# A change to a kernel

A Trainium2 kernel in raw Bass. Each change is traced through the code before it is run; then its result is given, and at the end why.

## The inputs

From the reference program:

~~~python
D_MODEL = 1024
BATCH = 1
SEQ = 256
DEPTH = 1
DEC_BATCH = 8
DEC_SEQ = 1
PAST_LEN = 2048
PAGE_SIZE = 128
C_CONF = D_MODEL
CONF_GROUPS = 16
K_CONF = 31
D_INNER = D_MODEL
SSM_HEAD_DIM = 64
N_SSM_HEADS = D_INNER // SSM_HEAD_DIM
N_SSM_GROUPS = 4
D_STATE = 128
K_SSM = 4
CHUNK = 128
CONV_DIM = D_INNER + 2 * N_SSM_GROUPS * D_STATE
D_MIX = C_CONF + D_INNER
IN_COLS = 2 * C_CONF + D_INNER + CONV_DIM + N_SSM_HEADS
N_EXPERT_GROUPS = 4
EXPERTS_PER_GROUP = 4
N_EXPERTS = N_EXPERT_GROUPS * EXPERTS_PER_GROUP
TOP_K = 2
D_FF_EXPERT = D_MODEL // 2
PLE_DIM = 256
EPS = 1e-6
kernel_name = 'hybrid_conv_ssd_hmoe_step'
~~~

The reference program's inputs, by name, type and shape:

~~~text
x_prompt: float32 [1, 256, 1024]
x_sample: float32 [8, 1, 1024]
p_prompt: float32 [1, 1, 256, 256]
p_sample: float32 [1, 8, 1, 256]
state_conf_conv: float32 [1, 8, 30, 1024]
state_ssm_conv: float32 [1, 8, 3, 2048]
state_ssm: float32 [1, 8, 16, 64, 128]
g_mix: float32 [1, 1024]
w_in: float32 [1, 1024, 5136]
conf_dw_w: float32 [1, 31, 1024]
conf_dw_b: float32 [1, 1024]
conf_ln_g: float32 [1, 1024]
conf_ln_b: float32 [1, 1024]
ssm_conv_w: float32 [1, 4, 2048]
ssm_conv_b: float32 [1, 2048]
dt_bias: float32 [1, 16]
a_log: float32 [1, 16]
d_skip: float32 [1, 16]
ssm_norm_g: float32 [1, 1024]
w_out: float32 [1, 2048, 1024]
g_ffn: float32 [1, 1024]
w_rg: float32 [1, 1024, 4]
b_rg: float32 [1, 4]
w_re: float32 [1, 1024, 16]
b_re: float32 [1, 16]
w_gate_e: float32 [1, 16, 1024, 512]
w_up_e: float32 [1, 16, 1024, 512]
w_down_e: float32 [1, 16, 512, 1024]
g_ple: float32 [1, 1024]
w_ple_gate: float32 [1, 1024, 1024]
w_ple: float32 [1, 256, 1024]
g_final: float32 [1024]
~~~

## The kernel

This version passes the check below. Parts that the changes do not touch are left out, as marked.

~~~python
from contextlib import ExitStack
import numpy as np
import concourse.bass as bass
from concourse import mybir
ALU = mybir.AluOpType
ACT = mybir.ActivationFunctionType
AX = mybir.AxisListType
F32 = mybir.dt.float32
I32 = mybir.dt.int32
P = 128
D = 1024
KD = D // P
NPR = 256
NSM = 8
T = NPR + NSM
KC = 31
KS = 4
NH = 16
HD = 64
NG = 4
NX = 16
Q = 128
NE = 16
CAP = 64
MAXQ = -(-T // CAP)
PAIRS = NE // 2
FF = 512
EPS = 1e-6
SLOT = 2048
MIXR = 4
MOER = 12
NWIN = 20
NWOUT = 8
MOE_SLOT = [9, 8, 4, 5, 6, 7, 10, 11, 0, 1, 2, 3]
W_IN_ORDER = [(kind, i) for g in range(4) for kind, i in (("g", g), ("x", 2 * g), ("x", 2 * g + 1))] + \
             [("g", g) for g in range(4, 8)] + [("z", i) for i in range(4)]
NEARLY = 12
AT = {ki: n for n, ki in enumerate(W_IN_ORDER)}
TOK = [(0, 128), (128, 128), (256, 8)]
PRM = {}
_at = 0
# ... lines 42 to 45 left out
NPRM = _at
def build(nc, xT, pT, w_in, w_dt, w_out, w_moe, w_router, b_router, w_pleg, w_ple, params, hparams,
          conf_s, ssm_s, state_s, yT, conf_p_out, ssm_p_out, h_p_out, conf_s_out, ssm_s_out, h_s_out):
    with ExitStack() as ctx:
        def sb(name, shape, dt=F32):
            return ctx.enter_context(nc.sbuf_tensor(name, shape, dt))
        def sem(name):
            return ctx.enter_context(nc.semaphore(name))
# ... lines 54 to 57 left out
        ident = sb("ident", [P, P])
        mean_k = sb("mean_k", [P, P])
        mean_g = sb("mean_g", [P, P])
        causal_w = sb("causal", [P, P + NSM])
        causal = causal_w[:, 0:P]
        ones_r = causal_w[0:NSM, NSM:]
        eps = sb("eps", [P, 1])
        glu = sb("glu", [P, KD, KC - 1 + NPR])
        cat = sb("cat", [P, 2 * KD, T])
        xraw = sb("xraw", [P, NX, KS - 1 + NPR])
        xraw_s = sb("xraw_s", [P, NX, KS, NSM])
        xbc = sb("xbc", [P, NX, T])
        btok = sb("btok", [P, 2, NG, P])
        hst = sb("hst", [P, D])
        cbm = sb("cbm", [P, 2, NG, P])
        mexp = sb("mexp", [P, 2, 4, P])
# ... lines 74 to 79 left out
        hs = sb("hs", [NH, 6, T])
        htok = sb("htok", [P, 6, NH])
        chd = sb("chd", [P, KD, 16])
        dtx = sb("dtx", [P, KD, NSM])
        wdt = sb("wdt", [P, KD, NH])
        scratch = ring[:, MIXR:MOER, :].rearrange("p a b -> p (a b)")
        state = scratch[:, 0:8192].rearrange("p (j b n) -> p j b n", j=KD, b=NSM)
        bdiag = scratch[:, 8192:9216].rearrange("p (b n) -> p b n", b=NSM)
        cdiag = scratch[:, 9216:10240].rearrange("p (b n) -> p b n", b=NSM)
        glu_s = scratch[:, 10240:12224].rearrange("p (j k b) -> p j k b", j=KD, k=KC)
        zs = scratch[:, 12288:12288 + KD * T].rearrange("p (j n) -> p j n", j=KD)
        x0 = xraw[:, :, :].rearrange("p a b -> p (a b)")
        xdt = x0[:, 0:2 * D].rearrange("p (c n) -> p c n", c=2)
        xdec = x0[:, 2 * D:4 * D].rearrange("p (c n) -> p c n", c=2)
        bc_s = x0[:, 0:D]
        dtx_s = mexp[:, :, :, :].rearrange("p a b c -> p (a b c)")
        ddiag = [cbm[:, :, :, :].rearrange("p c g n -> p (c g) n"), btok[:, :, :, :].rearrange("p c g n -> p (c g) n")]
        a0 = xbc[:, :, :].rearrange("p a b -> p (a b)")
        utok = a0[:, 0:3 * D].rearrange("p (t n) -> p t n", t=3)
        sel = a0[:, 3072:3456].rearrange("p (t n) -> p t n", t=3)
# ... lines 100 to 109 left out
        before = c0[:, 896:1024]
        ones = c0[:, 1024:1152]
        r0 = mexp[:, :, :, :].rearrange("p a b c -> p (a b c)")
        def small(at, n):
            return r0[:, at:at + 3 * n].rearrange("p (t n) -> p t n", t=3)
# ... lines 115 to 129 left out
        ps = ctx.enter_context(nc.psum_tensor("ps", [P, 8, 512], F32))
        XT = [2, 3, 5, 6]
        BC = [4, 7]
        SC = [7, 2]
        def par(name, i=0, n=None):
            a, w = PRM[name]
            return prm[:, a + i:a + i + (1 if n is None else n)]
        in_x, in_prm, in_h, in_dt, in_cs, in_ss, in_st, in_wr, in_p = [sem("in_" + n) for n in
            ("x", "prm", "hparams", "wdt", "conf_s", "ssm_s", "state", "router", "ple")]
        consts = sem("consts")
# ... lines 140 to 152 left out
        conv_s_done = sem("conv_s_done")
        xconv_done = sem("xconv_done")
        xbc_ready = sem("xbc_ready")
# ... lines 156 to 168 left out
        xtok_ready = sem("xtok_ready")
# ... lines 170 to 174 left out
        dif_ready = sem("dif_ready")
        exp_ready = sem("exp_ready")
        ea_ready = sem("ea_ready")
# ... lines 178 to 180 left out
        st_ready = sem("st_ready")
        y_ready = sem("y_ready")
        hp_done = sem("hp_done")
        chd_psum = sem("chd_psum")
        chd_ready = sem("chd_ready")
        dtx_ready = sem("dtx_ready")
        ddiag_ready = sem("ddiag_ready")
        toks_psum = sem("toks_psum")
        toks_ready = sem("toks_ready")
        diag_ready = sem("diag_ready")
        cdiag_ready = sem("cdiag_ready")
        outer_psum = sem("outer_psum")
        cbc_psum = sem("cbc_psum")
        snew_ready = sem("snew_ready")
        ttr_done = sem("ttr_done")
        y_s_ready = sem("y_s_ready")
        ycat_ready = sem("ycat_ready")
# ... lines 198 to 203 left out
        out_conf_p, out_ssm_p, out_h_p, out_conf_s, out_ssm_s, out_h_s, out_y = [sem("out_" + n) for n in
            ("conf_p", "ssm_p", "h_p", "conf_s", "ssm_s", "h_s", "y")]
# ... lines 206 to 240 left out
        def _(sp):
            def read(n):
                if n < NWIN:
                    sp.wait_ge(proj_ready, 2 * n + 2)
                else:
                    sp.wait_ge(o_psum, n - NWIN + 1)
            for n in range(NWIN + NWOUT):
                if n >= MIXR:
                    read(n - MIXR)
                src = w_in[n] if n < NWIN else w_out[n - NWIN]
                sp.dma_start(ring[:, n % MIXR, :], src).then_inc(mix_loaded[n % MIXR], 16)
            last_user = {n % MIXR: n for n in range(NWIN + NWOUT)}
            for j in range(MOER):
                s = MOE_SLOT[j]
                if s < MIXR:
                    read(last_user[s])
                elif s >= 10:
                    sp.wait_ge(ycat_ready, 1)
                elif s == 9:
                    sp.wait_ge(out_conf_s, 16)
                    sp.wait_ge(conv_s_done, KD)
                elif s == 8:
                    sp.wait_ge(outer_psum, KD)
                else:
                    sp.wait_ge(out_h_s, 16 * KD)
                    sp.wait_ge(y_s_ready, KD)
                sp.dma_start(ring[:, s, :], w_moe[0, j]).then_inc(moe_loaded[j], 16)
            with sp.Fori(1, PAIRS) as pair:
                for j in range(MOER):
                    sp.wait_ge(moe_used[j], pair)
                    sp.dma_start(ring[:, MOE_SLOT[j], :], w_moe[pair, j]).then_inc(moe_loaded[j], 16)
            sp.wait_ge(routes, 1)
            end = sp.value_load(nsteps[0:1, 0:1], min_val=PAIRS, max_val=PAIRS * MAXQ)
            with sp.If(end > PAIRS):
# ... lines 275 to 279 left out
            for i in range(5):
                sp.wait_ge(moe_used[i], end)
                sp.dma_start(ring[:, MOE_SLOT[i], :], w_pleg[i] if i < 4 else w_ple).then_inc(ple_loaded, 16)
            sp.wait_ge(out_y, 16 * KD)
            for s, n in ((out_conf_p, 1), (out_ssm_p, 1), (out_h_p, 1), (out_conf_s, 1), (out_ssm_s, 1), (out_h_s, KD)):
                sp.wait_ge(s, 16 * n)
        @block.gpsimd
        def _(pool):
            g = nc.gpsimd
            g.memset(ident[:, :], 0.0)
            g.memset(mean_k[:, :], 1.0 / D)
            g.memset(mean_g[:, :], 1.0 / 256)
            g.memset(causal_w[:, :], 1.0)
            g.memset(eps[:, :], EPS)
            g.memset(glu[:, :, 0:KC - 1], 0.0)
            g.memset(xraw[:, :, 0:KS - 1], 0.0).then_inc(pool_self, 1)
            pool.wait_ge(pool_self, 1)
            g.affine_select(out=ident[:, :], in_=ident[:, :], compare_op=ALU.not_equal, fill=1.0, base=0,
                            pattern=[[-1, P]], channel_multiplier=1)
            g.affine_select(out=causal_w[:, :], in_=causal_w[:, :], compare_op=ALU.is_ge, fill=0.0, base=0,
                            pattern=[[1, P + NSM]], channel_multiplier=-1).then_inc(consts, 1)
            pool.dma_start(glu_s[:, :, 0:KC - 1, :], conf_s).then_inc(in_cs, 16)
            pool.dma_start(xraw_s[:, :, 0:KS - 1, :], ssm_s).then_inc(in_ss, 16)
            pool.dma_start(state, state_s).then_inc(in_st, 16)
            def decode(i):
                gr = i // 2
                if i % 2 == 0:
                    if gr:
                        pool.wait_ge(cbc_psum, gr)
                        pool.wait_ge(outer_psum, i)
                    for off, dst, done in ((NG * P, cdiag, cdiag_ready), (0, bdiag, diag_ready)):
                        g.affine_select(out=dst[0:NSM], in_=bc_s[0:NSM, off + gr * P:off + (gr + 1) * P].unsqueeze(1)
                                        .to_broadcast([NSM, NSM, P]), compare_op=ALU.is_equal, fill=0.0, base=0,
                                        pattern=[[-1, NSM], [0, P]], channel_multiplier=1).then_inc(done, 1)
                if i >= 2:
                    pool.wait_ge(outer_psum, i - 1)
                g.affine_select(out=ddiag[i % 2], in_=chd[:, i, 8:16].unsqueeze(2).to_broadcast([P, NSM, P]),
                                compare_op=ALU.is_equal, fill=0.0, base=0, pattern=[[0, NSM], [-1, P]],
                                channel_multiplier=1).then_inc(ddiag_ready, 1)
            pool.wait_ge(in_cs, 16)
            for j in range(KD):
                pool.wait_ge(proj_evac, 2 * AT["g", j] + 2)
                g.tensor_tensor(glu[:, j, KC - 1:], asg[:, 0, j % 2, 0:NPR], asg[:, 1, j % 2, 0:NPR], ALU.mult)
                g.tensor_tensor(glu_s[:, j, KC - 1, :], asg[:, 0, j % 2, NPR:T], asg[:, 1, j % 2, NPR:T],
                                ALU.mult).then_inc(glu_ready, 1)
                if j == 3:
                    pool.wait_ge(proj_evac, 2 * NEARLY)
                    pool.dma_start(ssm_p_out, xraw[:, :, NPR:]).then_inc(out_ssm_p, 16)
                    pool.wait_ge(in_ss, 16)
                    pool.dma_start(ssm_s_out, xraw_s[:, :, 1:, :]).then_inc(out_ssm_s, 16)
            pool.wait_ge(glu_ready, KD)
            pool.dma_start(conf_p_out, glu[:, :, NPR:]).then_inc(out_conf_p, 16)
            pool.dma_start(conf_s_out, glu_s[:, :, 1:, :]).then_inc(out_conf_s, 16)
            pool.wait_ge(hp_done, NG)
            pool.dma_start(h_p_out, hst[:, :]).then_inc(out_h_p, 16)
            pool.wait_ge(toks_ready, 1)
            decode(0)
            for j in range(KD):
                if j + 1 < KD:
                    decode(j + 1)
                pool.wait_ge(snew_ready, j + 1)
                pool.dma_start(h_s_out[:, j], state[:, j]).then_inc(out_h_s, 16)
            pool.wait_ge(m_out_ready, KD)
            pool.wait_ge(out_conf_p, 16)
            pool.dma_start(wr, w_router).then_inc(in_wr, 16)
            pool.dma_start(br, b_router).then_inc(in_wr, 16)
            g.memset(ones, 1.0)
            g.memset(before, 1.0)
# ... lines 348 to 358 left out
        def _(act):
            a = nc.scalar
            n_self = [0]
            def link(ins):
                n_self[0] += 1
                ins.then_inc(act_self, 1)
                act.wait_ge(act_self, n_self[0])
# ... lines 366 to 371 left out
            def inv_root(i, bank, wait_sem, out_sem, n=1):
                act.wait_ge(wait_sem, i)
                act.wait_ge(consts, 1)
                link(a.activation(lnv[:, 0:n, :], ps[:, bank:bank + n, 0:T], ACT.Ln, bias=eps[:, 0:1]))
                a.activation(ps[:, bank:bank + n, 0:T], lnv[:, 0:n, :], ACT.Exp, scale=-0.5).then_inc(out_sem, 1)
                act.wait_ge(out_sem, i)
# ... lines 378 to 386 left out
            def evacuate(s):
                kind, i = W_IN_ORDER[s]
                if kind == "g" and i >= 2:
                    act.wait_ge(glu_ready, i - 1)
                for q in range(2):
                    n = 2 * s + q
                    bank = n % 4 if s < NEARLY else n % 2
                    act.wait_ge(proj_ready, n + 1)
                    if kind == "g":
                        ins = a.activation(asg[:, q, i % 2, :], ps[:, bank, 0:T], ACT.Sigmoid if q else ACT.Copy)
                    elif kind == "x":
                        a.activation(xraw[:, 2 * i + q, KS - 1:], ps[:, bank, 0:NPR], ACT.Copy)
                        ins = a.activation(xraw_s[:, 2 * i + q, KS - 1, :], ps[:, bank, NPR:T], ACT.Copy)
                    else:
                        ins = a.activation(zs[:, 2 * i + q, :], ps[:, bank, 0:T], ACT.Silu)
                    ins.then_inc(proj_evac, 1)
            act.wait_ge(pool_self, 1)
            for s in range(NEARLY):
                evacuate(s)
                if s == 5:
                    act.wait_ge(dt_dve, 1)
                    for c in range(2):
                        a.activation(hs[:, 4, c * Q:(c + 1) * Q], hs[:, 3, c * Q:(c + 1) * Q], ACT.Exp, scale=-1.0,
                                     bias=hs[:, 3, (c + 1) * Q - 1:(c + 1) * Q])
                    a.activation(hs[:, 4, NPR:T], hs[:, 5, NPR:T], ACT.Exp).then_inc(dt_act, 1)
            def exp_of(i):
                act.wait_ge(dif_ready, i + 1)
                a.activation(mexp[:, i % 2, :, :], mexp[:, i % 2, :, :], ACT.Exp).then_inc(exp_ready, 1)
            def exp_carry(i):
                if i > NG:
                    act.wait_ge(y_psum, i)
                a.activation(ea[:, :, :], ps[:, BC[i % 2], :].rearrange("p (r n) -> p r n", r=4), ACT.Exp)\
                    .then_inc(ea_ready, 1)
            def new_state(i):
                act.wait_ge(outer_psum, i + 1)
                a.activation(state[:, i].rearrange("p (a b) n -> p a (b n)", a=2), ps[:, 5:7, :], ACT.Copy)\
                    .then_inc(snew_ready, 1)
            evacuate(NEARLY)
            evacuate(NEARLY + 1)
            for m in range(0, NX, 2):
                act.wait_ge(xconv_done, m // 2 + 1)
                a.activation(xbc[:, m:m + 2, 0:NPR], xbc[:, m:m + 2, 0:NPR], ACT.Silu).then_inc(xbc_ready, 1)
            act.wait_ge(xconv_done, NX // 2 + 1)
            a.activation(xbc[:, :, NPR:T], xbc[:, :, NPR:T], ACT.Silu).then_inc(xbc_ready, 1)
            for c in range(2):
                act.wait_ge(btok_psum, c + 1)
# ... lines 433 to 435 left out
            for i in range(2 * NG):
                if i + 1 < 2 * NG:
                    exp_of(i + 1)
                    if i + 1 >= NG:
                        exp_carry(i + 1)
                if i % 2 == 0:
                    evacuate(NEARLY + 2 + i // 2)
            for i in range(KD):
                new_state(i)
                if i in (1, 4):
                    evacuate(18 if i == 1 else 19)
            act.wait_ge(ln_xc, 1)
            act.wait_ge(out_conf_p, 16)
            a.activation(glu[:, :, 0:T], cat[:, 0:8, :], ACT.Square).then_inc(ln_sq, 1)
# ... lines 450 to 497 left out
        def _(pe):
            mm = nc.tensor.matmul
            tr = nc.tensor.transpose
            def mean_of(x, bank, w, n0=0, n=KD):
                for k in range(n):
                    ins = mm(ps[:, bank, 0:T], w[:, :], x[:, n0 + k, 0:T], start=(k == 0), stop=(k == n - 1))
                return ins
# ... lines 505 to 512 left out
            def project(s):
                pe.wait_ge(mix_loaded[s % MIXR], 16 * (s // MIXR + 1))
                wv = ring[:, s % MIXR, :].rearrange("p (k n) -> p k n", k=KD)
                for q in range(2):
                    n = 2 * s + q
                    if n >= 4:
                        pe.wait_ge(proj_evac, n - 3 if s <= NEARLY else n - 1)
                    for k in range(KD):
                        ins = mm(ps[:, n % (4 if s < NEARLY else 2), 0:T], wv[:, k, q * P:(q + 1) * P], u[:, k, :],
                                 start=(k == 0), stop=(k == KD - 1))
                    ins.then_inc(proj_ready, 1)
            def spread(i):
                c, gr = divmod(i, NG)
                if i < 2:
                    pe.wait_ge(btok_ready, i + 1)
                else:
                    pe.wait_ge(dif_ready, i - 1)
                    if i - 2 >= NG:
                        pe.wait_ge(ea_ready, i - 2 - NG + 1)
                for r in range(4):
                    hd = 4 * gr + r
                    ins = mm(ps[:, BC[i % 2], r * P:(r + 1) * P], ident[0:NH, hd:hd + 1].to_broadcast([NH, P]),
                             hs[:, 3, c * Q:(c + 1) * Q], start=True, stop=True)
                ins.then_inc(bc_psum, 1)
            def item(i):
# ... lines 538 to 552 left out
                        mm(o, hst[:, hd * HD:(hd + 1) * HD], ea[:, r, :], start=False, stop=True)
                mm(ps[:, bank, 256:512], btok[:, c, gr, :], xdec[:, c, gr * 256:(gr + 1) * 256],
                   start=True, stop=True).then_inc(y_psum, 1)
            def decode_rows():
                pe.wait_ge(ea_ready, NG)
                pe.wait_ge(dif_ready, 2 * NG)
                for hd in range(NH):
                    j, q = hd // 2, HD * (hd % 2)
                    ins = mm(ps[q:q + HD, 4, 16 * j:16 * j + 16], ident[0:NH, hd:hd + 1].to_broadcast([NH, HD]),
                             hs[:, 2:6:2, NPR:T], start=True, stop=True)
                ins.then_inc(chd_psum, 1)
                pe.wait_ge(dtx_ready, 1)
                pe.wait_ge(y_ready, 2 * NG)
                for j in range(KD):
                    tr(ps[0:NSM, BC[j // 4], (j % 4) * P:(j % 4 + 1) * P], dtx[:, j, :], ident[:, :])
                for m in range(8):
                    ins = tr(ps[0:NSM, 5 + m // 4, (m % 4) * P:(m % 4 + 1) * P], xbc[:, 8 + m, NPR:T], ident[:, :])
                ins.then_inc(toks_psum, 1)
            def decode(i):
                gr = i // 2
                if i % 2 == 0:
                    pe.wait_ge(cdiag_ready, gr + 1)
                    pe.wait_ge(toks_ready, 1)
                    if gr:
                        pe.wait_ge(y_s_ready, 2 * gr)
                    for hf in range(2):
                        ins = mm(ps[:, BC[hf], :], ones_r, cdiag[0:NSM, 4 * hf:4 * hf + 4, :], start=True,
                                 stop=True)
                    ins.then_inc(cbc_psum, 1)
                    pe.wait_ge(diag_ready, gr + 1)
                if i == 0:
                    pe.wait_ge(in_st, 16)
                else:
                    pe.wait_ge(snew_ready, i)
                pe.wait_ge(ddiag_ready, i + 1)
                for b in range(NSM):
                    o = ps[:, 5 + b // 4, (b % 4) * P:(b % 4 + 1) * P]
                    mm(o, dtx_s[0:NSM, i * P:(i + 1) * P], bdiag[0:NSM, b, :], start=True, stop=False)
                    ins = mm(o, ddiag[i % 2][:, b, :], state[:, i, b, :], start=False, stop=True)
                ins.then_inc(outer_psum, 1)
            for s in range(NEARLY + 2):
                project(s)
            pe.wait_ge(hrow_ready, 1)
            for v, row in enumerate((2, 1, 0)):
                for c in range(2):
                    ins = tr(ps[:, 7, (2 * v + c) * NH:(2 * v + c + 1) * NH], hs[:, row, c * Q:(c + 1) * Q],
                             ident[0:NH, 0:NH])
            ins.then_inc(htok_psum, 1)
            pe.wait_ge(proj_evac, 2 * NEARLY)
            for c in range(2):
                for hf in range(2):
                    for j in range(4):
                        if c == 0:
                            pe.wait_ge(xbc_ready, (4 * hf + j) // 2 + 1)
                        ins = tr(ps[:, XT[2 * c + hf], j * P:(j + 1) * P], xbc[:, 4 * hf + j, c * Q:(c + 1) * Q],
                                 ident[:, :])
# ... lines 609 to 624 left out
            for i in range(2 * NG):
                item(i)
                if i + 2 < 2 * NG:
                    spread(i + 2)
                if i % 2 == 0:
                    project(NEARLY + 2 + i // 2)
            decode_rows()
            for i in range(KD):
                decode(i)
                if i in (1, 4):
                    project(18 if i == 1 else 19)
            pe.wait_ge(conv_done, KD)
            pe.wait_ge(conv_s_done, KD)
            mean_of(cat, 2, mean_k).then_inc(ln_mean, 1)
            pe.wait_ge(ln_sq, 1)
            mean_of(glu, 2, mean_k).then_inc(ln_var, 1)
            pe.wait_ge(gsq_ready, 1)
# ... lines 642 to 683 left out
            def gather():
                for c in range(KD):
                    for t, (_, tn) in enumerate(TOK):
                        ins = mm(ps[:, 5 + c // 4, (c % 4) * P:(c % 4 + 1) * P], utok[0:tn, t, c * P:(c + 1) * P],
                                 sel[0:tn, t, :], start=(t == 0), stop=(t == 2))
                ins.then_inc(xg_psum, 1)
# ... lines 690 to 763 left out
        def _(dve):
            v = nc.vector
            n_self = [0]
            def link(ins):
                n_self[0] += 1
                ins.then_inc(dve_self, 1)
                dve.wait_ge(dve_self, n_self[0])
            def mark(ins):
                n_self[0] += 1
                ins.then_inc(dve_self, 1)
                return n_self[0]
            def normed(out, gain, i, out_sem, wait=True):
                dve.wait_ge(rs_ready, i)
                for j in range(KD):
                    v.scalar_tensor_tensor(out=out[:, j, :], in0=h[:, j, :], scalar=par(gain, j), in1=ps[:, 4, 0:T],
                                           op0=ALU.mult, op1=ALU.mult).then_inc(out_sem, 1)
# ... lines 780 to 782 left out
            X, E, DT, ACS, DEC, A = range(6)
# ... lines 784 to 806 left out
            def decode_conv_x():
                dve.wait_ge(in_ss, 16)
                pr = prod[:, :].rearrange("p (m k b) -> p m k b", m=8, k=KS)
                xw = par("xconv_w", 0, NX * KS).rearrange("p (m k) -> p m k", m=NX)
                for m in (0, 8):
                    link(v.tensor_tensor(pr, xraw_s[:, m:m + 8], xw[:, m:m + 8].unsqueeze(3).to_broadcast([P, 8, KS, NSM]),
                                         ALU.mult))
                    link(v.tensor_reduce(xbc[:, m:m + 8, NPR:T], pr.rearrange("p m k b -> p m b k"), AX.X, ALU.add))
                v.tensor_tensor(xbc[:, :, NPR:T], xbc[:, :, NPR:T],
                                par("xconv_b", 0, NX).unsqueeze(2).to_broadcast([P, NX, NSM]), ALU.add)\
                    .then_inc(xconv_done, 1)
            cw = par("conv_w", 0, KD * KC)
            def decode_conv(j):
                dve.wait_ge(glu_ready, j + 1)
                pr = prod[:, 0:KC * NSM].rearrange("p (k b) -> p k b", k=KC)
                link(v.tensor_tensor(pr, glu_s[:, j], cw[:, j * KC:(j + 1) * KC].unsqueeze(2).to_broadcast([P, KC, NSM]),
                                     ALU.mult))
                link(v.tensor_reduce(cat[:, j, NPR:T], pr.rearrange("p k b -> p b k"), AX.X, ALU.add))
                v.tensor_scalar(cat[:, j, NPR:T], cat[:, j, NPR:T], par("conv_b", j), None, ALU.add)\
                    .then_inc(conv_s_done, 1)
# ... lines 827 to 845 left out
            def conv(j, k0, k1):
                if k0 == 0:
                    dve.wait_ge(glu_ready, j + 1)
                    if j:
                        dve.wait_ge(conv_done, j)
                    if j > 4:
                        dve.wait_ge(conv_s_done, j)
                for k in range(k0, k1):
                    src, w, q = glu[:, j, k:k + NPR], par("conv_w", j * KC + k), k % 2
                    acc = prod[:, :] if q else cat[:, j, 0:NPR]
                    if k < 2:
# ... lines 857 to 872 left out
            for j in range(4):
                decode_conv(j)
                dve.wait_ge(conv_s_done, j + 1)
            dve.wait_ge(dt_act, 5)
            v.tensor_tensor(hs[:, E, 0:NPR], hs[:, DT, 0:NPR], hs[:, DEC, 0:NPR], ALU.mult).then_inc(hrow_ready, 1)
            dve.wait_ge(htok_psum, 1)
            v.tensor_copy(htok[:, :, :], ps[:, 7, 0:6 * NH].rearrange("p (v n) -> p v n", v=6)).then_inc(htok_ready, 1)
            dve.wait_ge(htok_ready, 1)
            dve.wait_ge(out_ssm_p, 16)
            for i in range(4):
# ... lines 883 to 894 left out
            def spread_done(i):
                c, gr = divmod(i, NG)
                dve.wait_ge(exp_ready, i + 1)
                v.tensor_tensor(mexp[:, i % 2, :, :], mexp[:, i % 2, :, :],
                                cbm[:, c, gr, :].unsqueeze(1).to_broadcast([P, 4, P]), ALU.mult).then_inc(m_ready, 1)
                if c == 1:
                    dve.wait_ge(ea_ready, gr + 1)
                    link(v.tensor_copy(cdec[:, :], ea[:, :, P - 1]))
                    v.tensor_tensor(ea[:, :, :], ea[:, :, :],
                                    xbc[:, 12 + gr, Q:2 * Q].unsqueeze(1).to_broadcast([P, 4, P]), ALU.mult)\
                        .then_inc(ce_ready, 1)
# ... lines 906 to 922 left out
            def difference(i):
                c, gr = divmod(i, NG)
                dve.wait_ge(bc_psum, i + 1)
                if i >= 2:
                    dve.wait_ge(y_psum, i - 1)
                for r in range(4):
                    hd = 4 * gr + r
                    ins = v.tensor_scalar(mexp[:, i % 2, r, :], ps[:, BC[i % 2], r * P:(r + 1) * P],
                                          htok[:, 4 + c, hd:hd + 1], 0.0, ALU.add, ALU.min)
                ins.then_inc(dif_ready, 1)
            def decode_rows():
                dve.wait_ge(chd_psum, 1)
                dve.wait_ge(xbc_ready, NX // 2 + 1)
                link(v.tensor_copy(chd[:, :, :], ps[:, 4, 0:128].rearrange("p (j n) -> p j n", j=KD)))
                v.tensor_tensor(dtx[:, :, :], xbc[:, 0:KD, NPR:T], chd[:, :, 0:8], ALU.mult).then_inc(dtx_ready, 1)
                dve.wait_ge(toks_psum, 1)
                for i in range(2):
                    v.tensor_copy(dtx_s[0:NSM, i * 512:(i + 1) * 512], ps[0:NSM, BC[i], :])
                v.tensor_copy(bc_s[0:NSM, :].rearrange("p (a b) -> p a b", a=2), ps[0:NSM, 5:7, :])\
                    .then_inc(toks_ready, 1)
            def decode(i):
                dve.wait_ge(snew_ready, i + 1)
                dve.wait_ge(cbc_psum, i // 2 + 1)
                for b in range(NSM):
                    if i or b:
                        dve.wait_ge(ttr_done, NSM * i + b)
                    v.tensor_tensor_reduce(out=prod[:, 0:P], in0=state[:, i, b, :],
                                           in1=ps[:, BC[b // 4], (b % 4) * P:(b % 4 + 1) * P], scale=1.0, scalar=0.0,
                                           op0=ALU.mult, op1=ALU.add, accum_out=cat[:, 8 + i, NPR + b:NPR + b + 1])\
                        .then_inc(ttr_done, 1)
                dve.wait_ge(ttr_done, NSM * (i + 1))
                v.scalar_tensor_tensor(out=cat[:, 8 + i, NPR:T], in0=xbc[:, i, NPR:T], scalar=par("d_skip", i),
                                       in1=cat[:, 8 + i, NPR:T], op0=ALU.mult, op1=ALU.add).then_inc(y_s_ready, 1)
            dve.wait_ge(xbc_ready, 8)
            difference(0)
            for i in range(2 * NG):
                j = 4 + i // 2
# ... lines 960 to 968 left out
                if i % 2:
                    dve.wait_ge(conv_done, j + 1)
                    decode_conv(j)
            dve.wait_ge(conv_s_done, KD)
            decode_rows()
            for i in range(KD):
                decode(i)
            dve.wait_ge(y_s_ready, KD)
            dve.wait_ge(ln_mean, 1)
            v.tensor_tensor(cat[:, 0:8, :], cat[:, 0:8, :],
                            ps[:, 2, 0:T].unsqueeze(1).to_broadcast([P, KD, T]), ALU.subtract).then_inc(ln_xc, 1)
            dve.wait_ge(proj_evac, 2 * NWIN)
            v.tensor_tensor(cat[:, 8:16, :], cat[:, 8:16, :], zs, ALU.mult).then_inc(ycat_ready, 1)
            dve.wait_ge(ln_rs, 1)
            v.tensor_tensor(cat[:, 0:8, :], cat[:, 0:8, :],
# ... lines 984 to 1004 left out
            def first_of(d, c, low, onehot):
                link(v.tensor_scalar(c, d, 0.0, -8.0, ALU.is_ge, ALU.mult))
                link(v.tensor_tensor(c, c, i4, ALU.add))
                link(v.tensor_reduce(low, c, AX.X, ALU.min))
                link(v.tensor_tensor(onehot, c, b4(low), ALU.is_equal))
# ... lines 1010 to 1057 left out
            def make_sel():
                for t in range(3):
                    ins = v.tensor_scalar(sel[:, t, :], iota_s, gs1[:, t, :], None, ALU.is_equal)
                return ins
            def add_sel():
                for t in range(3):
                    ins = v.scalar_tensor_tensor(out=sel[:, t, :], in0=iota_s, scalar=gs2[:, t, :], in1=sel[:, t, :],
                                                 op0=ALU.is_equal, op1=ALU.add)
                return ins
# ... lines 1067 to 1112 left out
    def feat(a, n):
        a = f(a)
        return np.moveaxis(a.reshape(a.shape[:-1] + (n, P)), (-1, -2), (0, 1))
    def slots(w, k, n):
        w = f(w)
        return w.reshape(k, P, w.shape[1] // n, n).transpose(2, 1, 0, 3).reshape(-1, P, k * n)
# ... lines 1119 to 1149 left out
_OUTS = [("yT", (P, KD, T)), ("conf_p_out", (P, KD, KC - 1)), ("ssm_p_out", (P, NX, KS - 1)), ("h_p_out", (P, D)),
         ("conf_s_out", (P, KD, KC - 1, NSM)), ("ssm_s_out", (P, NX, KS - 1, NSM)), ("h_s_out", (P, KD, NSM, P))]
def kernel(**inputs):
# ... lines 1153 to 1156 left out
    for name, a in _layout(inputs).items():
        arrays[f"in_{name}"] = a
        args[name] = nc.dram_tensor(f"in_{name}", a.shape, F32, kind="ExternalInput").ap()
    for name, shape in _OUTS:
        args[name] = nc.dram_tensor(f"out_{name}", shape, F32, kind="ExternalOutput").ap()
# ... lines 1162 to 1176 left out
~~~

## The check

Each version is built for the chip and then run in the instruction-level simulator with its race detector on. The run must end, and the outputs must be finite and agree with the reference within bounds. A version can fail by a data race, a semaphore race, a deadlock, NaN or inf, wrong values, a read of memory that it has not written, or a refusal by the build. The simulator fills memory that was never written with NaN and refuses most reads of bytes that still belong to an earlier tile.

## Change 1, to the kernel above

~~~diff
--- before.py
+++ after.py
@@ -31,10 +31,11 @@
 MOER = 12
 NWIN = 20
 NWOUT = 8
-MOE_SLOT = [9, 8, 4, 5, 6, 7, 10, 11, 0, 1, 2, 3]
+MOE_SLOT = [8, 4, 5, 6, 7, 9, 10, 11, 0, 1, 2, 3]
 W_IN_ORDER = [(kind, i) for g in range(4) for kind, i in (("g", g), ("x", 2 * g), ("x", 2 * g + 1))] + \
              [("g", g) for g in range(4, 8)] + [("z", i) for i in range(4)]
 NEARLY = 12
+SLOT_AFTER = {0: 14, 2: 15, 4: 16, 5: 17, 6: 18, 7: 19}
 AT = {ki: n for n, ki in enumerate(W_IN_ORDER)}
 TOK = [(0, 128), (128, 128), (256, 8)]
 PRM = {}
@@ -58,9 +59,7 @@
         ident = sb("ident", [P, P])
         mean_k = sb("mean_k", [P, P])
         mean_g = sb("mean_g", [P, P])
-        causal_w = sb("causal", [P, P + NSM])
-        causal = causal_w[:, 0:P]
-        ones_r = causal_w[0:NSM, NSM:]
+        causal = sb("causal", [P, P])[:, :]
         eps = sb("eps", [P, 1])
         glu = sb("glu", [P, KD, KC - 1 + NPR])
         cat = sb("cat", [P, 2 * KD, T])
@@ -84,16 +83,13 @@
         wdt = sb("wdt", [P, KD, NH])
         scratch = ring[:, MIXR:MOER, :].rearrange("p a b -> p (a b)")
         state = scratch[:, 0:8192].rearrange("p (j b n) -> p j b n", j=KD, b=NSM)
-        bdiag = scratch[:, 8192:9216].rearrange("p (b n) -> p b n", b=NSM)
-        cdiag = scratch[:, 9216:10240].rearrange("p (b n) -> p b n", b=NSM)
+        outer = scratch[:, 8192:10240].rearrange("p (q b n) -> p q b n", q=2, b=NSM)
         glu_s = scratch[:, 10240:12224].rearrange("p (j k b) -> p j k b", j=KD, k=KC)
-        zs = scratch[:, 12288:12288 + KD * T].rearrange("p (j n) -> p j n", j=KD)
+        zs = scratch[:, 12224:12224 + KD * T].rearrange("p (j n) -> p j n", j=KD)
+        cbc = scratch[:, 14336:16384].rearrange("p (q b n) -> p q b n", q=2, b=NSM)
         x0 = xraw[:, :, :].rearrange("p a b -> p (a b)")
         xdt = x0[:, 0:2 * D].rearrange("p (c n) -> p c n", c=2)
         xdec = x0[:, 2 * D:4 * D].rearrange("p (c n) -> p c n", c=2)
-        bc_s = x0[:, 0:D]
-        dtx_s = mexp[:, :, :, :].rearrange("p a b c -> p (a b c)")
-        ddiag = [cbm[:, :, :, :].rearrange("p c g n -> p (c g) n"), btok[:, :, :, :].rearrange("p c g n -> p (c g) n")]
         a0 = xbc[:, :, :].rearrange("p a b -> p (a b)")
         utok = a0[:, 0:3 * D].rearrange("p (t n) -> p t n", t=3)
         sel = a0[:, 3072:3456].rearrange("p (t n) -> p t n", t=3)
@@ -181,16 +177,11 @@
         st_ready = sem("st_ready")
         y_ready = sem("y_ready")
         hp_done = sem("hp_done")
-        chd_psum = sem("chd_psum")
-        chd_ready = sem("chd_ready")
         dtx_ready = sem("dtx_ready")
-        ddiag_ready = sem("ddiag_ready")
-        toks_psum = sem("toks_psum")
-        toks_ready = sem("toks_ready")
-        diag_ready = sem("diag_ready")
-        cdiag_ready = sem("cdiag_ready")
-        outer_psum = sem("outer_psum")
+        bbc_psum = sem("bbc_psum")
         cbc_psum = sem("cbc_psum")
+        cbc_ready = sem("cbc_ready")
+        outer_ready = sem("outer_ready")
         snew_ready = sem("snew_ready")
         ttr_done = sem("ttr_done")
         y_s_ready = sem("y_s_ready")
@@ -254,13 +245,12 @@
                 s = MOE_SLOT[j]
                 if s < MIXR:
                     read(last_user[s])
-                elif s >= 10:
+                elif s >= 9:
                     sp.wait_ge(ycat_ready, 1)
-                elif s == 9:
                     sp.wait_ge(out_conf_s, 16)
-                    sp.wait_ge(conv_s_done, KD)
+                    sp.wait_ge(y_s_ready, KD)
                 elif s == 8:
-                    sp.wait_ge(outer_psum, KD)
+                    sp.wait_ge(snew_ready, KD)
                 else:
                     sp.wait_ge(out_h_s, 16 * KD)
                     sp.wait_ge(y_s_ready, KD)
@@ -289,33 +279,23 @@
             g.memset(ident[:, :], 0.0)
             g.memset(mean_k[:, :], 1.0 / D)
             g.memset(mean_g[:, :], 1.0 / 256)
-            g.memset(causal_w[:, :], 1.0)
+            g.memset(causal[:, :], 1.0)
             g.memset(eps[:, :], EPS)
             g.memset(glu[:, :, 0:KC - 1], 0.0)
             g.memset(xraw[:, :, 0:KS - 1], 0.0).then_inc(pool_self, 1)
             pool.wait_ge(pool_self, 1)
             g.affine_select(out=ident[:, :], in_=ident[:, :], compare_op=ALU.not_equal, fill=1.0, base=0,
                             pattern=[[-1, P]], channel_multiplier=1)
-            g.affine_select(out=causal_w[:, :], in_=causal_w[:, :], compare_op=ALU.is_ge, fill=0.0, base=0,
-                            pattern=[[1, P + NSM]], channel_multiplier=-1).then_inc(consts, 1)
+            g.affine_select(out=causal[:, :], in_=causal[:, :], compare_op=ALU.is_ge, fill=0.0, base=0,
+                            pattern=[[1, P]], channel_multiplier=-1).then_inc(consts, 1)
             pool.dma_start(glu_s[:, :, 0:KC - 1, :], conf_s).then_inc(in_cs, 16)
             pool.dma_start(xraw_s[:, :, 0:KS - 1, :], ssm_s).then_inc(in_ss, 16)
             pool.dma_start(state, state_s).then_inc(in_st, 16)
-            def decode(i):
-                gr = i // 2
-                if i % 2 == 0:
-                    if gr:
-                        pool.wait_ge(cbc_psum, gr)
-                        pool.wait_ge(outer_psum, i)
-                    for off, dst, done in ((NG * P, cdiag, cdiag_ready), (0, bdiag, diag_ready)):
-                        g.affine_select(out=dst[0:NSM], in_=bc_s[0:NSM, off + gr * P:off + (gr + 1) * P].unsqueeze(1)
-                                        .to_broadcast([NSM, NSM, P]), compare_op=ALU.is_equal, fill=0.0, base=0,
-                                        pattern=[[-1, NSM], [0, P]], channel_multiplier=1).then_inc(done, 1)
-                if i >= 2:
-                    pool.wait_ge(outer_psum, i - 1)
-                g.affine_select(out=ddiag[i % 2], in_=chd[:, i, 8:16].unsqueeze(2).to_broadcast([P, NSM, P]),
-                                compare_op=ALU.is_equal, fill=0.0, base=0, pattern=[[0, NSM], [-1, P]],
-                                channel_multiplier=1).then_inc(ddiag_ready, 1)
+            def new_states(i):
+                pool.wait_ge(outer_ready, i + 1)
+                g.tensor_tensor(state[:, i], state[:, i], outer[:, i % 2], ALU.add).then_inc(snew_ready, 1)
+                pool.wait_ge(snew_ready, i + 1)
+                pool.dma_start(h_s_out[:, i], state[:, i]).then_inc(out_h_s, 16)
             pool.wait_ge(in_cs, 16)
             for j in range(KD):
                 pool.wait_ge(proj_evac, 2 * AT["g", j] + 2)
@@ -327,18 +307,16 @@
                     pool.dma_start(ssm_p_out, xraw[:, :, NPR:]).then_inc(out_ssm_p, 16)
                     pool.wait_ge(in_ss, 16)
                     pool.dma_start(ssm_s_out, xraw_s[:, :, 1:, :]).then_inc(out_ssm_s, 16)
+                if j == 6:
+                    new_states(0)
+                    new_states(1)
             pool.wait_ge(glu_ready, KD)
             pool.dma_start(conf_p_out, glu[:, :, NPR:]).then_inc(out_conf_p, 16)
             pool.dma_start(conf_s_out, glu_s[:, :, 1:, :]).then_inc(out_conf_s, 16)
+            for i in range(2, KD):
+                new_states(i)
             pool.wait_ge(hp_done, NG)
             pool.dma_start(h_p_out, hst[:, :]).then_inc(out_h_p, 16)
-            pool.wait_ge(toks_ready, 1)
-            decode(0)
-            for j in range(KD):
-                if j + 1 < KD:
-                    decode(j + 1)
-                pool.wait_ge(snew_ready, j + 1)
-                pool.dma_start(h_s_out[:, j], state[:, j]).then_inc(out_h_s, 16)
             pool.wait_ge(m_out_ready, KD)
             pool.wait_ge(out_conf_p, 16)
             pool.dma_start(wr, w_router).then_inc(in_wr, 16)
@@ -417,10 +395,25 @@
                     act.wait_ge(y_psum, i)
                 a.activation(ea[:, :, :], ps[:, BC[i % 2], :].rearrange("p (r n) -> p r n", r=4), ACT.Exp)\
                     .then_inc(ea_ready, 1)
-            def new_state(i):
-                act.wait_ge(outer_psum, i + 1)
-                a.activation(state[:, i].rearrange("p (a b) n -> p a (b n)", a=2), ps[:, 5:7, :], ACT.Copy)\
-                    .then_inc(snew_ready, 1)
+            def decode(i):
+                if i == 0:
+                    act.wait_ge(in_st, 16)
+                    act.wait_ge(dtx_ready, 1)
+                for b in range(NSM):
+                    a.activation(state[:, i, b, :], state[:, i, b, :], ACT.Copy, scale=chd[:, i, 8 + b:9 + b])
+                act.wait_ge(bbc_psum, i // 2 + 1)
+                if i >= 2:
+                    act.wait_ge(snew_ready, i - 1)
+                for b in range(NSM):
+                    ins = a.activation(outer[:, i % 2, b, :], ps[:, 2 + b // 4, (b % 4) * P:(b % 4 + 1) * P], ACT.Copy,
+                                       scale=dtx[:, i, b:b + 1])
+                ins.then_inc(outer_ready, 1)
+            def keep_c(gr):
+                act.wait_ge(cbc_psum, gr + 1)
+                if gr >= 2:
+                    act.wait_ge(y_s_ready, 2 * gr - 2)
+                a.activation(cbc[:, gr % 2].rearrange("p (a b) n -> p a (b n)", a=2), ps[:, 2:4, :], ACT.Copy)\
+                    .then_inc(cbc_ready, 1)
             evacuate(NEARLY)
             evacuate(NEARLY + 1)
             for m in range(0, NX, 2):
@@ -439,11 +432,12 @@
                     if i + 1 >= NG:
                         exp_carry(i + 1)
                 if i % 2 == 0:
-                    evacuate(NEARLY + 2 + i // 2)
-            for i in range(KD):
-                new_state(i)
-                if i in (1, 4):
-                    evacuate(18 if i == 1 else 19)
+                    decode(i)
+                    decode(i + 1)
+                else:
+                    keep_c(i // 2)
+                if i in SLOT_AFTER:
+                    evacuate(SLOT_AFTER[i])
             act.wait_ge(ln_xc, 1)
             act.wait_ge(out_conf_p, 16)
             a.activation(glu[:, :, 0:T], cat[:, 0:8, :], ACT.Square).then_inc(ln_sq, 1)
@@ -553,43 +547,18 @@
                         mm(o, hst[:, hd * HD:(hd + 1) * HD], ea[:, r, :], start=False, stop=True)
                 mm(ps[:, bank, 256:512], btok[:, c, gr, :], xdec[:, c, gr * 256:(gr + 1) * 256],
                    start=True, stop=True).then_inc(y_psum, 1)
-            def decode_rows():
-                pe.wait_ge(ea_ready, NG)
-                pe.wait_ge(dif_ready, 2 * NG)
-                for hd in range(NH):
-                    j, q = hd // 2, HD * (hd % 2)
-                    ins = mm(ps[q:q + HD, 4, 16 * j:16 * j + 16], ident[0:NH, hd:hd + 1].to_broadcast([NH, HD]),
-                             hs[:, 2:6:2, NPR:T], start=True, stop=True)
-                ins.then_inc(chd_psum, 1)
-                pe.wait_ge(dtx_ready, 1)
-                pe.wait_ge(y_ready, 2 * NG)
-                for j in range(KD):
-                    tr(ps[0:NSM, BC[j // 4], (j % 4) * P:(j % 4 + 1) * P], dtx[:, j, :], ident[:, :])
-                for m in range(8):
-                    ins = tr(ps[0:NSM, 5 + m // 4, (m % 4) * P:(m % 4 + 1) * P], xbc[:, 8 + m, NPR:T], ident[:, :])
-                ins.then_inc(toks_psum, 1)
-            def decode(i):
-                gr = i // 2
-                if i % 2 == 0:
-                    pe.wait_ge(cdiag_ready, gr + 1)
-                    pe.wait_ge(toks_ready, 1)
-                    if gr:
-                        pe.wait_ge(y_s_ready, 2 * gr)
-                    for hf in range(2):
-                        ins = mm(ps[:, BC[hf], :], ones_r, cdiag[0:NSM, 4 * hf:4 * hf + 4, :], start=True,
-                                 stop=True)
-                    ins.then_inc(cbc_psum, 1)
-                    pe.wait_ge(diag_ready, gr + 1)
-                if i == 0:
-                    pe.wait_ge(in_st, 16)
+            def spread_rows(m, gr, out_sem):
+                if m == 12:
+                    pe.wait_ge(outer_ready, 2 * gr + 2)
+                elif gr:
+                    pe.wait_ge(cbc_ready, gr)
                 else:
-                    pe.wait_ge(snew_ready, i)
-                pe.wait_ge(ddiag_ready, i + 1)
+                    pe.wait_ge(xtok_ready, 4)
+                    pe.wait_ge(xbc_ready, NX // 2 + 1)
                 for b in range(NSM):
-                    o = ps[:, 5 + b // 4, (b % 4) * P:(b % 4 + 1) * P]
-                    mm(o, dtx_s[0:NSM, i * P:(i + 1) * P], bdiag[0:NSM, b, :], start=True, stop=False)
-                    ins = mm(o, ddiag[i % 2][:, b, :], state[:, i, b, :], start=False, stop=True)
-                ins.then_inc(outer_psum, 1)
+                    ins = mm(ps[:, 2 + b // 4, (b % 4) * P:(b % 4 + 1) * P],
+                             xbc[:, m + gr, NPR + b:NPR + b + 1].to_broadcast([P, P]), ident[:, :], start=True, stop=True)
+                ins.then_inc(out_sem, 1)
             for s in range(NEARLY + 2):
                 project(s)
             pe.wait_ge(hrow_ready, 1)
@@ -597,6 +566,10 @@
                 for c in range(2):
                     ins = tr(ps[:, 7, (2 * v + c) * NH:(2 * v + c + 1) * NH], hs[:, row, c * Q:(c + 1) * Q],
                              ident[0:NH, 0:NH])
+            for hd in range(NH):
+                j, q = hd // 2, HD * (hd % 2)
+                ins = mm(ps[q:q + HD, 7, P + 16 * j:P + 16 * j + 16], ident[0:NH, hd:hd + 1].to_broadcast([NH, HD]),
+                         hs[:, 2:6:2, NPR:T], start=True, stop=True)
             ins.then_inc(htok_psum, 1)
             pe.wait_ge(proj_evac, 2 * NEARLY)
             for c in range(2):
@@ -627,12 +600,11 @@
                 if i + 2 < 2 * NG:
                     spread(i + 2)
                 if i % 2 == 0:
-                    project(NEARLY + 2 + i // 2)
-            decode_rows()
-            for i in range(KD):
-                decode(i)
-                if i in (1, 4):
-                    project(18 if i == 1 else 19)
+                    spread_rows(8, i // 2, bbc_psum)
+                else:
+                    spread_rows(12, i // 2, cbc_psum)
+                if i in SLOT_AFTER:
+                    project(SLOT_AFTER[i])
             pe.wait_ge(conv_done, KD)
             pe.wait_ge(conv_s_done, KD)
             mean_of(cat, 2, mean_k).then_inc(ln_mean, 1)
@@ -850,6 +822,8 @@
                         dve.wait_ge(conv_done, j)
                     if j > 4:
                         dve.wait_ge(conv_s_done, j)
+                    if j > 5:
+                        dve.wait_ge(y_s_ready, 2 * (j - 5))
                 for k in range(k0, k1):
                     src, w, q = glu[:, j, k:k + NPR], par("conv_w", j * KC + k), k % 2
                     acc = prod[:, :] if q else cat[:, j, 0:NPR]
@@ -876,6 +850,7 @@
             dve.wait_ge(dt_act, 5)
             v.tensor_tensor(hs[:, E, 0:NPR], hs[:, DT, 0:NPR], hs[:, DEC, 0:NPR], ALU.mult).then_inc(hrow_ready, 1)
             dve.wait_ge(htok_psum, 1)
+            v.tensor_copy(chd[:, :, :], ps[:, 7, P:2 * P].rearrange("p (j n) -> p j n", j=KD))
             v.tensor_copy(htok[:, :, :], ps[:, 7, 0:6 * NH].rearrange("p (v n) -> p v n", v=6)).then_inc(htok_ready, 1)
             dve.wait_ge(htok_ready, 1)
             dve.wait_ge(out_ssm_p, 16)
@@ -930,30 +905,21 @@
                     ins = v.tensor_scalar(mexp[:, i % 2, r, :], ps[:, BC[i % 2], r * P:(r + 1) * P],
                                           htok[:, 4 + c, hd:hd + 1], 0.0, ALU.add, ALU.min)
                 ins.then_inc(dif_ready, 1)
-            def decode_rows():
-                dve.wait_ge(chd_psum, 1)
-                dve.wait_ge(xbc_ready, NX // 2 + 1)
-                link(v.tensor_copy(chd[:, :, :], ps[:, 4, 0:128].rearrange("p (j n) -> p j n", j=KD)))
-                v.tensor_tensor(dtx[:, :, :], xbc[:, 0:KD, NPR:T], chd[:, :, 0:8], ALU.mult).then_inc(dtx_ready, 1)
-                dve.wait_ge(toks_psum, 1)
-                for i in range(2):
-                    v.tensor_copy(dtx_s[0:NSM, i * 512:(i + 1) * 512], ps[0:NSM, BC[i], :])
-                v.tensor_copy(bc_s[0:NSM, :].rearrange("p (a b) -> p a b", a=2), ps[0:NSM, 5:7, :])\
-                    .then_inc(toks_ready, 1)
             def decode(i):
                 dve.wait_ge(snew_ready, i + 1)
-                dve.wait_ge(cbc_psum, i // 2 + 1)
+                dve.wait_ge(cbc_ready, i // 2 + 1)
                 for b in range(NSM):
-                    if i or b:
+                    if b:
                         dve.wait_ge(ttr_done, NSM * i + b)
                     v.tensor_tensor_reduce(out=prod[:, 0:P], in0=state[:, i, b, :],
-                                           in1=ps[:, BC[b // 4], (b % 4) * P:(b % 4 + 1) * P], scale=1.0, scalar=0.0,
+                                           in1=cbc[:, i // 2 % 2, b, :], scale=1.0, scalar=0.0,
                                            op0=ALU.mult, op1=ALU.add, accum_out=cat[:, 8 + i, NPR + b:NPR + b + 1])\
                         .then_inc(ttr_done, 1)
                 dve.wait_ge(ttr_done, NSM * (i + 1))
                 v.scalar_tensor_tensor(out=cat[:, 8 + i, NPR:T], in0=xbc[:, i, NPR:T], scalar=par("d_skip", i),
                                        in1=cat[:, 8 + i, NPR:T], op0=ALU.mult, op1=ALU.add).then_inc(y_s_ready, 1)
-            dve.wait_ge(xbc_ready, 8)
+            dve.wait_ge(xbc_ready, NX // 2 + 1)
+            v.tensor_tensor(dtx[:, :, :], xbc[:, 0:KD, NPR:T], chd[:, :, 0:8], ALU.mult).then_inc(dtx_ready, 1)
             difference(0)
             for i in range(2 * NG):
                 j = 4 + i // 2
@@ -969,10 +935,12 @@
                 if i % 2:
                     dve.wait_ge(conv_done, j + 1)
                     decode_conv(j)
-            dve.wait_ge(conv_s_done, KD)
-            decode_rows()
-            for i in range(KD):
-                decode(i)
+                    if i >= 3:
+                        dve.wait_ge(conv_s_done, j + 1)
+                        decode(i - 3)
+                        decode(i - 2)
+            decode(6)
+            decode(7)
             dve.wait_ge(y_s_ready, KD)
             dve.wait_ge(ln_mean, 1)
             v.tensor_tensor(cat[:, 0:8, :], cat[:, 0:8, :],
~~~

### Trace

1. The hunks, in order.
- `MOE_SLOT` is reordered; `SLOT_AFTER` is new.
- `causal` shrinks to [P, P], and `ones_r` goes.
- In `scratch`: `outer` 8192:10240 replaces `bdiag`/`cdiag`, `zs` moves to 12224:14336, `cbc` is 14336:16384. The aliases `bc_s`, `dtx_s` and `ddiag` go.
- Semaphores: nine old names become `bbc_psum`, `cbc_ready`, `outer_ready`, beside `cbc_psum`, `dtx_ready`, `snew_ready`.
- SP: the waits for slots 8 to 11 change.
- Pool: `new_states` adds `outer` to `state` and stores it.
- ACT: `decode` scales `state` and fills `outer` from banks 2, 3; `keep_c` copies banks 2, 3 to `cbc`.
- PE: `spread_rows` writes banks 2, 3; the head rows go to bank 7, columns 128:256; projections follow `SLOT_AFTER`.
- DVE: `chd` is copied early, `dtx` comes before the loop, `decode` is interleaved, `conv` gains a wait.

2. Space. Ring slots 4 to 11 hold 8 × 2048 = 16384 columns. `state` fills slots 4 to 7 and `outer` slot 8. `glu_s` takes 10240:12224 (8·31·8 = 1984). `zs` takes 8·264 = 2112 columns, 12224:14336, over slots 9 and 10. `cbc` fills slot 11. Nothing overlaps.

3. SP. Is a slot reloaded while in use? Slot 8 waits for `snew_ready` 8, after the last Pool read of `outer`. Slots 4 to 7 wait for every `out_h_s` store and for `y_s_ready` 8. Slots 9 to 11 wait for `ycat_ready` (last `zs` read), `out_conf_s` and `y_s_ready` 8 (last `cbc` read). The dropped `conv_s_done` wait is implied: DVE waits for `conv_s_done` 8 at i = 7, before `ycat_ready`. These loads are covered.

4. Head rows. PE writes 6·16 = 96 columns of bank 7 by transposes and then columns 128:256, and increments `htok_psum` last. DVE copies `chd` and then `htok`, with `htok_ready` on the second. The in-order DVE queue and `dve.wait_ge(htok_ready, 1)` put the `chd` write before the `dtx` multiply. ACT reads `chd` and `dtx` only after `dtx_ready` 1. `hs` rows 2 and 4 precede `hrow_ready`, through `dt_act` 5. No unwritten operand is read here.

5. Arithmetic and legality of `spread_rows`. The stationary operand is one column of `xbc` broadcast to [P, P], and the moving one is `ident`, so every output row m holds x[n]. Eight 128-column blocks fill banks 2 and 3, four each, each block complete with `start=True, stop=True`; another block's cleared bits cannot hurt a finished block. ACT multiplies row p by `dtx[p, i, b]`, which gives the outer product; Pool adds it to the decayed state. Pool touches only SBUF here, as the Trainium skill's PSUM page demands. The value matches the old formula.

6. Progress, first trip i = 0. PE `spread_rows(8,0)` waits for `xtok_ready` 4 and `xbc_ready` 9, then sets `bbc_psum` 1. ACT `decode(0)`, `decode(1)` bring `outer_ready` to 2, then evacuate slot 14, `proj_evac` 30. Pool's j = 6 gets that count, finishes glu 6, runs `new_states(0)` and `(1)`: `snew_ready` 2. At i = 1 PE waits for `outer_ready` 2 and ACT `keep_c(0)` sets `cbc_ready` 1. No cycle appears.

7. Middle trips. At i = 2 ACT `decode(2)`, `(3)` need `snew_ready` 1 and 2, both available; slot 15 gives `proj_evac` 32, so Pool passes j = 7. At i = 3 DVE `decode(0)`, `(1)` need `snew_ready` 2 and `cbc_ready` 1. At i = 5 `keep_c(2)` needs `y_s_ready` 2, which those two supply, and protects `cbc` half 0. DVE `decode(2)`, `(3)` need `snew_ready` 4 and `cbc_ready` 2, set by i = 2 and i = 3 work. PE's project(17) needs `proj_evac` 33 and 34, from slot 16 at ACT i = 4. The chain advances.

8. Last trips. At i = 6 PE `spread_rows(8,3)` waits for `cbc_ready` 3; ACT fills `outer` with `snew_ready` 5 and 6. At i = 7 PE `spread_rows(12,3)` waits for `outer_ready` 8, sets `cbc_psum` 4; ACT `keep_c(3)` needs that and `y_s_ready` 4, from DVE at i = 5. DVE's final `decode(6)` needs `cbc_ready` 4 and `snew_ready` 7. No deadlock is visible, with `item` and lines 960-968 left out.

9. DVE reuse of `prod`. The first wait in `decode` is now `if b`. Each `decode` ends on `ttr_done` NSM·(i+1), so the next b = 0 is ordered behind it. `decode_conv`'s read of `prod` is linked. `conv(6)` waits for `y_s_ready` 2, `conv(7)` for 4. Safe.

10. Banks 2 and 3 between uses. Who last reads them before each write? `spread_rows(12, gr)` waits for `outer_ready` 2gr+2, behind ACT's `outer` reads. `spread_rows(8, gr)` waits for `cbc_ready` gr, behind `keep_c(gr-1)`. `SC` also names bank 2; its first read is in left-out lines, so nothing is concluded there. One reader remains: `keep_c(3)`, whose completion is `cbc_ready` 4. The next PE writer of bank 2 is `mean_of(cat, 2, mean_k)`, preceded only by `pe.wait_ge(conv_done, KD)` and `pe.wait_ge(conv_s_done, KD)`.

11. Does some indirect path order them? Between the two, PE runs `project(19)`: n = 38 and 39 wait for `proj_evac` 37 and 38. Those are slot 18's evacuations, which ACT issues at i = 6, ahead of `keep_c(3)`. Evacuation 19 follows `keep_c(3)`, but nothing on PE waits for 39 or 40 before the mean.

12. Through DVE: `conv_s_done` 8 comes from `decode_conv(7)`, which the printed code issues before `decode(4)` and `decode(5)`; those need only `cbc_ready` 3. The `cbc_ready` 4 wait is in `decode(6)`, after the loop. `ea_ready` 4 and `exp_ready` 8 come from ACT's i = 6 trip, also before `keep_c(3)`. In the printed lines nothing carries `keep_c(3)`'s completion to PE. So ACT's read of `ps[:, 2:4, :]` and PE's write of `ps[:, 2, 0:T]` are unordered. The removed `decode` kept its PSUM work in banks 4 to 7, so the unchanged mean waits never had to cover such a reader.

13. Could the intervening work hide it? The sixteen matmuls of `project(19)` probably take longer than one ACT copy, so the values may well come out right. Elapsed time is not an order. The Trainium skill's PSUM page asks for a semaphore guard by bank and quadrant, and says a TensorE write against a ScalarE read there is a collision.

14. Weighing. Space, arithmetic, progress and the SP reloads close on printed lines. The one open access is `keep_c(3)` on bank 2 against the first mean, missing an edge on every schedule. A race detector that works from ordering should report it before any output comparison; if it needs overlap in time, the version would probably pass. The forecast is a data race.

Verdict before the run: it fails with a data race (chance of passing: 30 in 100).

### Result

The version failed with a data race.

~~~text
PsumBankConflict: PSUM bank conflict (core 0): PE WRITE(ps) and the earlier Activation READ(ps) both use PSUM bank 2, partitions 0-31, and nothing orders them: the earlier instruction is Activation instruction #223 and engine PE is only synchronized with Activation instructions through #222.
Prior Instruction I-769 : ACT Activation wait:S[y_s_ready]>=4 out=[dt.float32@ring_set+23552:[[24576, 128], [1, 1024]]] in=[dt.float32@ps_set+1024:[[4096, 128], [1, 1024]], 0, 1, 0] func=ActivationFunctionType.Copy  update:S[cbc_ready]++1
Current Instruction I-1564 :  PE Matmult wait:S[conv_s_done]>=8 out=[dt.float32@ps_set+1024:[[4096, 128], [1, 264]]] in=[dt.float32@cat_set:[[4224, 128], [1, 264]], dt.float32@mean_k_set:[[128, 128], [1, 128]]] start_tensor_calc=True stop_tensor_calc=False tile_size=(128, 128) tile_position=(0, 0) 
~~~

## Trying a fix

Step 12 found this fault. The message's ACT #223, I-769, waiting for y_s_ready 4, is keep_c(3) reading banks 2 and 3. PE I-1564 is the first mean writing bank 2, synchronized only through #222. PE needs cbc_ready 4 before that write.

~~~diff
--- before.py
+++ after.py
@@ -608,4 +608,5 @@
             pe.wait_ge(conv_done, KD)
             pe.wait_ge(conv_s_done, KD)
+            pe.wait_ge(cbc_ready, NG)
             mean_of(cat, 2, mean_k).then_inc(ln_mean, 1)
             pe.wait_ge(ln_sq, 1)
~~~

The fourth cbc_ready increment sits on keep_c(3), so the wait orders its read before the mean. That copy needs cbc_psum 4 and y_s_ready 4, both produced before the mean, so no cycle arises. Later PE writes follow ln_sq, which lies behind ln_xc and the end of DVE's decode work. A hidden second fault in later SP reloads or left-out lines remains possible, but the printed waits cover the reloads, so a pass is likely. Chance of passing: 87 in 100.

The patched version passed the check.

The run confirms that one wait on PE closes the reported conflict and that nothing else fails the check; the patched version was not run on a chip. The patch cures the fault. `cbc_ready` 4 is the exact count of the last copy, and all of the change stays. It gives up only the overlap of that copy with the first mean, which is the hazard itself.

## Why change 1 failed

The deciding rule comes from the message and the Trainium skill's PSUM page: a TensorE write and a ScalarE read of one bank and quadrant need an order. The page says an overlap on the chip raises `PSUM_COLLISION` and mostly corrupts the read. Before the change the late ACT reader `new_state` used banks 5 and 6, and the spread C rows stayed in banks 4 and 7, so the mean needed no such wait.

The trace in hindsight. The forecast of a data race was right, and by the true cause. Steps 10 to 12 decided it, and they hold.

Step 1 is false where it says "nine old names": the diff removes eight semaphores (`chd_psum`, `chd_ready`, `ddiag_ready`, `toks_psum`, `toks_ready`, `diag_ready`, `cdiag_ready`, `outer_psum`); `dtx_ready` and `cbc_psum` stay.

Step 4's claim about `dt_act` 5 and step 8's progress rested partly on left-out lines, so step 14 goes too far where it says that progress closes on printed lines; step 10 rightly concluded nothing about `SC`, whose uses are in left-out lines. Step 14's doubt whether the detector needs overlap in time is settled as far as the message goes: it objects that "nothing orders them". The other printed closures fit the patched version, which passed with one added wait, and the run showed no second fault.

To carry over. When a change gives a PSUM bank a new late access on one engine, find the next access of the same bank and quadrant by another engine. Check that a wait ahead of it, directly or through other engines, can pass only after that late access has completed, not merely after an earlier trip of the same loop.
